# A change to a kernel

A Trainium2 kernel in raw Bass. Each change is traced through the code before it is run; then its result is given, and at the end why.

## The inputs

From the reference program:

~~~python
D_MODEL = 2048
BATCH = 1
SEQ = 256
DEPTH = 2
D_MIX = D_MODEL
D_POOL = D_MIX // 2
POOL_WINDOWS = (2, 4, 8, 16)
N_POOL_GROUPS = len(POOL_WINDOWS)
POOL_C = D_POOL // N_POOL_GROUPS
N_HEADS = 8
NOPE_DIM = 128
ROPE_DIM = 64
V_DIM = 128
D_ATT = N_HEADS * V_DIM
Q_LORA = D_MODEL // 4
KV_LORA = D_MODEL // 4
ROPE_THETA = 10000.0
Q_BLOCK = 128
D_IN = D_POOL + Q_LORA + KV_LORA + ROPE_DIM
D_FF = 5632
CONV_W = 3
PLE_DIM = 256
EPS = 1e-6
kernel_name = 'hybrid_pool_mla_convffn_ple'
_drawn_inputs = setup_inputs
def setup_inputs(seed: int = 0) -> dict:
    key = jax.random.key(seed)
    ks = jax.random.split(key, 24)
    f32 = jnp.float32
    def nrm(k, shape, fan_in):
        return jax.random.normal(k, shape, f32) * (fan_in ** -0.5)
    def gain(k, shape):
        return 1.0 + 0.02 * jax.random.normal(k, shape, f32)
    return {
        'x': jax.random.normal(ks[0], (BATCH, SEQ, D_MODEL), f32),
        'p': jax.random.normal(ks[1], (DEPTH, BATCH, SEQ, PLE_DIM), f32),
        'positions': jnp.broadcast_to(jnp.arange(SEQ, dtype=jnp.int32), (BATCH, SEQ)),
        'norm_mix_g': gain(ks[2], (DEPTH, D_MODEL)),
        'w_in': nrm(ks[3], (DEPTH, D_MODEL, D_IN), D_MODEL),
        'pool_w': nrm(ks[4], (DEPTH, N_POOL_GROUPS, POOL_C, POOL_C), POOL_C),
        'pool_scale': gain(ks[5], (DEPTH, D_POOL)),
        'q_norm_g': gain(ks[6], (DEPTH, Q_LORA)),
        'w_uq': nrm(ks[7], (DEPTH, Q_LORA, N_HEADS * (NOPE_DIM + ROPE_DIM)), Q_LORA),
        'kv_norm_g': gain(ks[8], (DEPTH, KV_LORA)),
        'w_ukv': nrm(ks[9], (DEPTH, KV_LORA, N_HEADS * (NOPE_DIM + V_DIM)), KV_LORA),
        'w_out': nrm(ks[10], (DEPTH, D_MIX, D_MODEL), D_MIX),
        'norm_ffn_g': gain(ks[11], (DEPTH, D_MODEL)),
        'w_up': nrm(ks[12], (DEPTH, D_MODEL, 2 * D_FF), D_MODEL),
        'conv_w': nrm(ks[13], (DEPTH, CONV_W, D_FF), CONV_W),
        'conv_b': 0.01 * jax.random.normal(ks[14], (DEPTH, D_FF), f32),
        'w_down': nrm(ks[15], (DEPTH, D_FF, D_MODEL), D_FF),
        'norm_ple_g': gain(ks[16], (DEPTH, D_MODEL)),
        'w_ple': nrm(ks[17], (DEPTH, PLE_DIM, D_MODEL), PLE_DIM),
        'w_ple_gate': nrm(ks[18], (DEPTH, D_MODEL, D_MODEL), D_MODEL),
        'final_norm_g': gain(ks[19], (D_MODEL,)),
    }
def setup_inputs(seed=0):
    import zlib
    import numpy as np
    out = dict(_drawn_inputs(seed))
    spreads = {}
    factors = {'norm_mix_g': 3.844,
     'pool_scale': 3.944,
     'q_norm_g': 8.0,
     'kv_norm_g': 8.0,
     'norm_ffn_g': 3.499,
     'conv_b': 8.0,
     'norm_ple_g': 8.0,
     'final_norm_g': 2.917}
    for name, (base, spread) in spreads.items():
        noise = np.random.default_rng([zlib.crc32(name.encode()), seed]).standard_normal(out[name].shape)
        drawn = base * np.exp(spread * noise) if base else spread * noise
        out[name] = __import__('jax').numpy.asarray(drawn.astype(out[name].dtype))
    for name, factor in factors.items():
        out[name] = (out[name] * factor).astype(out[name].dtype)
    return out
~~~

## The kernel

This version passes the check below. Parts that the changes do not touch are left out, as marked.

~~~python
from contextlib import ExitStack
import numpy as np
import concourse.bass as bass
from concourse import mybir
P = 128
F32 = mybir.dt.float32
F32R = mybir.dt.float32r
I32 = mybir.dt.int32
ACT = mybir.ActivationFunctionType
ALU = mybir.AluOpType
POOL_WINDOWS = (2, 4, 8, 16)
HEADS, NOPE, ROPE, VDIM = 8, 128, 64, 128
# ... lines 13 to 20 left out
POOL_SETUP = 44 + 4 * len(POOL_WINDOWS) + 4 * len(POOL_WINDOWS)
DVE_REDUCED = 18
BLK = 512
LATE = (6, 6, 4)
T_BANKS = 4
# ... lines 26 to 85 left out
def build(nc, x, p, positions, norm_mix_g, w_in, pool_w, pool_scale, q_norm_g, w_uq, kv_norm_g, w_ukv,
          w_out, norm_ffn_g, w_up, conv_w, conv_b, w_down, norm_ple_g, w_ple, w_ple_gate, final_norm_g, out):
    L, D, _ = w_in.shape
    S = x.shape[1]
# ... lines 90 to 93 left out
    TT = S // P
    plan = layer_plan(D, D_FF)
    N_BLK, UNITS, KT = plan["n_blk"], plan["units"], plan["kt"]
    CH, BL, JB = plan["chunk"], plan["block"], plan["job"]
# ... lines 98 to 102 left out
    SCALE = float(NOPE + ROPE) ** -0.5
# ... lines 104 to 120 left out
    POOL_S = 3 * KT
# ... lines 122 to 128 left out
    with ExitStack() as ctx:
        def sb(name, shape, dt=F32, scope=ctx):
            return scope.enter_context(nc.sbuf_tensor(name, shape, dt))
        def sem(name):
            return ctx.enter_context(nc.semaphore(name))
        sumsq = sb("sumsq", [P, TT, N_BLK])
        sumsq_lat = sb("sumsq_lat", [P, 2, TT])
        rstds = sb("rstds", [P, 6, TT])
        rstd = {n: rstds[:, i, :] for i, n in enumerate(("mix", "q", "kv", "ffn", "ple", "final"))}
        band_lo = sb("band_lo", [P, len(POOL_WINDOWS), 16], F32R)
# ... lines 139 to 144 left out
        h = sb("h", [P, TT, D])
        ident = sb("ident", [P, P])
        mask = sb("mask", [P, 2 * P])
        band_hi = sb("band_hi", [P, len(POOL_WINDOWS), 3 * P], F32R)
# ... lines 149 to 152 left out
        prm_all = sb("prm_all", [P, L + 1, N_PRM])
        prm = prm_all[:, L, :]
        part = sb("part", [P, TT, 2])
        mean = sb("mean", [P, TT])
        consts = sb("consts", [P, 5, TT])
        C_D, C_LORA, C_EPS, C_POWER, C_HALF = range(5)
        soft = sb("soft", [P, 4, 2, TT])
        mx, nmx, psums, prec = (soft[:, i] for i in range(4))
# ... lines 161 to 166 stand in the diff
            pos_f = sb("pos_f", [P, TT], scope=scope)
            inv_freq = sb("inv_freq", [P, ROPE // 2], scope=scope)
            ang = sb("ang", [P, TT, ROPE // 2], scope=scope)
            turns = sb("turns", [P, 2, TT, ROPE // 2], scope=scope)
            red = sb("red", [P, 2, TT, ROPE // 2], scope=scope)
            table_word = sb("table_word", [P, 1], scope=scope)
        with ExitStack() as scope:
            with ExitStack() as early:
                lat = sb("lat", [P, 2, TT, BLK], scope=early)
                kr_tok = sb("kr_tok", [P, TT, P], scope=early)
                kr_in = sb("kr_in", [P, TT, ROPE], scope=early)
                kr_tmp = sb("kr_tmp", [P, 2, TT, ROPE // 2], scope=early)
                sq_lat = sb("sq_lat", [P, TT, BLK], scope=early)
            with ExitStack() as early:
# ... lines 181 to 190 left out
        with ExitStack() as scope:
# ... lines 192 to 199 left out
            sq_h = sb("sq_h", [P, TT, BLK], mybir.dt.bfloat16, scope=scope)
        with ExitStack() as scope:
            pw = sb("pw", [P, 2, TT, 2 * BLK], scope=scope)
            sg = sb("sg", [P, 2, TT, BLK], scope=scope)
        with ExitStack() as scope:
            fin_g = sb("fin_g", [P, D], scope=scope)
        acc = [ctx.enter_context(nc.psum_tensor(f"acc{i}", [P, 2, BLK], F32)) for i in range(2)]
        tps = ctx.enter_context(nc.psum_tensor("tps", [P, T_BANKS, BLK], F32))
# ... lines 208 to 215 left out
        acc_free = [sem(f"acc_free{i}") for i in range(2)]
# ... lines 217 to 226 left out
        stored = sem("stored")
# ... lines 228 to 232 left out
        h_ready = sem("h_ready")
        sq_done = sem("sq_done")
        sq_lat_done = sem("sq_lat_done")
        rstd_step = sem("rstd_step")
        rstd_done = sem("rstd_done")
# ... lines 238 to 271 left out
        fin_done = sem("fin_done")
        fin_gained = sem("fin_gained")
        fin_wide = sem("fin_wide")
        first_rows = sem("first_rows")
        h_part = sem("h_part")
# ... lines 277 to 281 left out
        SQ = N_BLK - 1
# ... lines 283 to 288 left out
        def block_ready(eng, l, b, v=None):
            base = l * (2 * CHUNKS) if v is None else l * (2 * CHUNKS) + v * UNIT_HALVES
            eng.wait_ge(w_used, base + (HALF_SLOTS + LAST[b] + 1))
# ... lines 292 to 302 left out
        def _(sp):
            def load(l, c, pieces):
                slot = c % RAW_SLOTS
                sp.wait_ge(lo_done, 2 * CHUNKS * l + 2 * c + 2)
                sp.sem_inc(slot_seen, 1)
                src, width, shape = pieces
                dst = raw[:, slot, 0:width]
                if shape is not None:
                    dst = dst.rearrange("p (a b) -> p a b", b=shape)
                sp.dma_start(dst, src).then_inc(raw_landed[slot], 16)
            def load_first(l):
                sp.wait_ge(lo_done, 2 * CHUNKS * l + 2)
                sp.sem_inc(slot_seen, 1)
# ... lines 316 to 327 left out
            for l in range(L):
# ... lines 329 to 364 left out
                def load_at(l, c, before, pieces):
                    slot = c % RAW_SLOTS
                    sp.wait_ge(lo_done, 2 * CHUNKS * l + 2 * before + 2 * c + 2)
                    sp.sem_inc(slot_seen, 1)
                    src, width, shape = pieces
                    sp.dma_start(raw[:, slot, 0:width].rearrange("p (a b) -> p a b", b=shape),
                                 src).then_inc(raw_landed[slot], 16)
                c = gate_up(l, 0, c)
                with sp.Fori(1, UNITS) as u:
# ... lines 374 to 387 left out
                    load(l, c, (rows(w_ple, l, 0, 2, i * 2 * BLK, 2 * BLK), CHUNK, 2 * BLK))
                    c += 1
                    for j in (2 * i, 2 * i + 1):
                        for k in range(KT // 4):
                            load(l, c, square(w_ple_gate, l, k, j * BLK))
                            c += 1
# ... lines 394 to 404 stand in the diff
            n = [0]
            def step(ins):
                n[0] += 1
                ins.then_inc(pool_setup, 1)
            def after():
                pool.wait_ge(pool_setup, n[0])
            step(pool.memset(ident[:, :], 0.0))
            step(pool.memset(mask[:, :], 0.0))
            for i, value in enumerate((1.0 / D, 1.0 / LORA, EPS, -0.5, 0.5)):
                step(pool.memset(consts[:, i, :], value))
            step(pool.iota(inv_cnt[:, :], [[1, 16]], base=1, channel_multiplier=0,
                           allow_small_or_imprecise_dtypes=True))
            after()
            step(pool.affine_select(out=ident[:, :], in_=ident[:, :], compare_op=ALU.not_equal, fill=1.0,
                                    base=0, pattern=[[-1, P]], channel_multiplier=1))
            step(pool.affine_select(out=mask[:, P:2 * P], in_=mask[:, P:2 * P], compare_op=ALU.is_ge,
                                    fill=MASKED, base=0, pattern=[[-1, P]], channel_multiplier=1))
            for i in range(ROPE // 2):
                f = np.float32(1.0) / np.power(np.float32(THETA), np.float32(2 * i) / np.float32(ROPE))
                step(pool.memset(inv_freq[:, i:i + 1], float(f)))
            for g, w in enumerate(POOL_WINDOWS):
                step(pool.memset(band[:, g, :], 1.0 / w))
            after()
            pool.wait_ge(dve_setup, 1)
            for g, w in enumerate(POOL_WINDOWS):
                step(pool.tensor_copy(band[:, g, 0:w], inv_cnt[:, 0:w]))
            after()
            for g, w in enumerate(POOL_WINDOWS):
                for c0, cn in ((0, 2 * P), (2 * P, P)):
                    b = band[:, g, c0:c0 + cn]
                    step(pool.affine_select(out=b, in_=b, compare_op=ALU.is_ge, fill=0.0, base=0,
                                            pattern=[[1, cn]], channel_multiplier=-1))
                    after()
# ... lines 438 to 448 stand in the diff
                conv_landed, 16)
            pool.dma_start(rows_c[1][0:FKT], conv_w[:, 2].rearrange("l (k p) -> k l p", p=P)).then_inc(conv_landed, 16)
            pool.dma_start(rows_c[1][FKT:2 * FKT], conv_b.rearrange("l (k p) -> k l p", p=P)).then_inc(
                conv_landed, 16)
# ... lines 453 to 463 stand in the diff
                if src.shape[-1] == N_BLK and len(src.shape) == 3:
                    pool.tensor_tensor(part[:, :, :], src[:, :, 0:2], src[:, :, 2:4], ALU.add).then_inc(rstd_step, 1)
                    pool.wait_ge(rstd_step, step0 + 1)
                    pool.tensor_tensor(mean[:, :], part[:, :, 0], part[:, :, 1], ALU.add).then_inc(rstd_step, 1)
                    pool.wait_ge(rstd_step, step0 + 2)
                    k, src = 2, mean[:, :]
                pool.tensor_tensor(mean[:, :], src, consts[:, n_terms, :], ALU.mult).then_inc(rstd_step, 1)
                pool.wait_ge(rstd_step, step0 + k + 1)
                pool.tensor_tensor(mean[:, :], mean[:, :], consts[:, C_EPS, :], ALU.add).then_inc(rstd_step, 1)
                pool.wait_ge(rstd_step, step0 + k + 2)
                ins = pool.tensor_tensor(dst[:, :], mean[:, :], consts[:, C_POWER, :], ALU.pow)
                if halved:
                    ins.then_inc(rstd_step, 1)
                    pool.wait_ge(rstd_step, step0 + k + 3)
                    ins = pool.tensor_tensor(dst[:, :], dst[:, :], consts[:, C_HALF, :], ALU.mult)
                ins.then_inc(rstd_done, 1)
# ... lines 480 to 490 stand in the diff
                factor(5 * l + 3, sumsq[:, :, :], rstd["ffn"], C_D, STEPS * l + 8)
                block_ready(pool, l, BL["ffn"])
                pool.dma_start(p_tok[:, :, :], p_v[bass.ds(l, 1)].rearrange("l p t n -> p (l t) n")).then_inc(
                    p_landed, 16)
                pool.wait_ge(g_hi, UNITS * l + UNITS)
                pool.tensor_tensor(xa[1][:, 0:4, :], conv[:, :, :], xa[0][:, 0:4, :].bitcast(F32),
                                   ALU.subtract).then_inc(g_lo, 1)
                pool.wait_ge(sq_done, TT * (3 * N_BLK * l + SQ + 2 * N_BLK + 2))
                factor(5 * l + 4, sumsq[:, :, :], rstd["ple"], C_D, STEPS * l + 12, halved=True)
            pool.wait_ge(h_ready, 3 * N_BLK * L + 2)
            pool.dma_start(fin_g[:, :], final_norm_g.rearrange("(o n) -> o n", o=1).broadcast_to([P, D])).then_inc(
                fin_landed, 16)
            pool.wait_ge(fin_landed, 16)
            pool.wait_ge(h_ready, 3 * N_BLK * L + 3)
            pool.wait_ge(lo_done, 2 * CHUNKS * L + 2 * RAW_SLOTS)
            for t in range(TT):
                pool.tensor_tensor(h_g[:, t, :], h[:, t, 0:2 * BLK], fin_g[:, 0:2 * BLK], ALU.mult).then_inc(
                    fin_gained, 1)
            pool.wait_ge(rstd_done, 5 * L + 1)
            pool.wait_ge(sq_done, TT * (3 * N_BLK * L + SQ + 1))
            k = STEPS * L
            for dst, a, b, op in ((part[:, :, 0], sumsq[:, :, 0], sumsq[:, :, 1], ALU.add),
                                  (part[:, :, 1], part[:, :, 0], sumsq[:, :, 2], ALU.add),
                                  (part[:, :, 0], part[:, :, 1], consts[:, C_D, :], ALU.mult),
                                  (part[:, :, 1], part[:, :, 0], consts[:, C_EPS, :], ALU.add)):
# ... lines 516 to 529 stand in the diff
            act.dma_start(rows_g[0:KT], norm_mix_g.rearrange("l (k p) -> k l p", p=P)).then_inc(mix_landed, 16)
            load_x(act, 0)
            for i, g in ((1, norm_ffn_g), (2, norm_ple_g)):
                act.dma_start(rows_g[KT * i:KT * (i + 1)], g.rearrange("l (k p) -> k l p", p=P)).then_inc(
                    rows_landed, 16)
            act.dma_start(rows_g[POOL_S:POOL_S + PKT], pool_scale.rearrange("l (k p) -> k l p", p=P)).then_inc(
                rows_landed, 16)
            def split(l, m):
# ... lines 538 to 545 left out
                copy(w_hi[:, half_of(m), 0:n], raw[:, c % RAW_SLOTS, at:at + n], ACT.Copy).then_inc(hi_done, 1)
            def steps(l, a, b):
                for m in range(a, b):
                    if l * (2 * CHUNKS) + m + AHEAD < L * (2 * CHUNKS):
                        split(l, m + AHEAD)
            act.sem_inc(sq_done, TT)
            def gained(l, job, dst, kt, gain, done):
                act.wait_ge(t_ready, turned(l, job))
                for i in range(2):
                    ins = copy(dst[0][:, kt + i, :], tps[:, job % T_BANKS, i * S:(i + 1) * S], ACT.Copy,
                               scale=scalar_of(gain + i))
# ... lines 557 to 565 left out
            def angles():
                act.wait_ge(dve_setup, DVE_REDUCED)
                copy(sin[:, :, :], red[:, 0], ACT.Sin).then_inc(act_setup, 1)
                copy(cos[:, :, :], red[:, 1], ACT.Sin).then_inc(act_setup, 1)
                copy(table_word[:, :], inv_freq[:, 0:1], ACT.Tanh)
            def squares(l, j, number):
                if number != 0:
                    act.wait_ge(h_ready, 3 * N_BLK * l + N_BLK + number)
                for t in range(TT):
                    if number == 0 and t == 0:
                        act.wait_ge(h_part, l + 1)
                    elif number == 0:
                        act.wait_ge(h_ready, 3 * N_BLK * l + N_BLK)
# ... lines 579 to 584 stand in the diff
                if l > 0:
                    act.wait_ge(prm_ready, l + 2)
                def x_squares(j):
                    if l == 0:
                        act.wait_ge(x_landed[j], 16)
                    if l == 0 or j == N_BLK - 1:
                        squares(l, j, j - N_BLK + 1)
# ... lines 592 to 609 left out
                def latent(i):
                    b = BL["cq"] + 2 * i
                    block_ready(act, l, b)
                    if i == 0:
                        act.wait_ge(rstd_done, 5 * l + 2)
                        for t in range(TT):
                            copy(lat[:, i, t, :], acc[b % 2][:, t, :], ACT.Copy,
                                 scale=rstd["mix"][:, t:t + 1]).then_inc(acc_free[b % 2], 1)
                    else:
                        for t in range(TT):
                            copy(kr_in[:, t, :], acc[b % 2][:, t, KVR:LW], ACT.Copy,
                                 scale=rstd["mix"][:, t:t + 1]).then_inc(kr_out, 1)
                        for t in range(TT):
                            copy(lat[:, i, t, LW:LORA], acc[b % 2][:, t, 0:KVR], ACT.Copy,
                                 scale=rstd["mix"][:, t:t + 1]).then_inc(acc_free[b % 2], 1)
                    for t in range(TT):
                        act.wait_ge(acc_free[b % 2], BLOCKS * l + 2 * (b // 2 + 1) + t + 1)
                        if i == 1:
                            act.wait_ge(sq_lat_done, 2 * TT * l + t + 1)
                        copy(sq_lat[:, t, :], lat[:, i, t, :], ACT.Square,
                             accum_out=sumsq_lat[:, i, t:t + 1]).then_inc(sq_lat_done, 1)
# ... lines 631 to 640 left out
                for t in range(TT):
                    copy(lat[:, 1, t, 0:LW], acc[b % 2][:, t, 0:LW], ACT.Copy,
                         scale=rstd["mix"][:, t:t + 1]).then_inc(acc_free[b % 2], 1)
# ... lines 644 to 648 left out
                copy(k_hi[:, :], bank, ACT.Copy).then_inc(kr_hi, 1)
# ... lines 650 to 652 left out
                def pooled(i):
                    b = BL["pool"] + i
                    block_ready(act, l, b)
                    for t in range(TT):
                        copy(up_[0][:, t, :], acc[b % 2][:, t, :], ACT.Copy,
                             scale=rstd["mix"][:, t:t + 1]).then_inc(upool_hi, 1)
# ... lines 659 to 687 left out
                for i in range(2):
# ... lines 689 to 692 left out
                    copy(q_both[ROPE:P, 2 * i:2 * i + 2, 1, :], pair[ROPE:P], ACT.Copy).then_inc(qr_hi, 1)
# ... lines 694 to 703 left out
                def pool_rows(n):
                    b = BL["poolw"] + n
                    block_ready(act, l, b)
                    for k in range(4):
                        kt = 4 * n + k
                        copy(xb[0][:, kt, :], acc[b % 2][:, k // 2, (k % 2) * S:(k % 2 + 1) * S], ACT.Copy,
                             scale=scalar_of(POOL_S + kt)).then_inc(ypool_hi, 1)
                for i in range(HEADS + 2):
# ... lines 712 to 715 left out
                    if i >= 2:
                        act.wait_ge(t_ready, turned(l, JY[i - 2]))
                        copy(xb[0][:, PKT + i - 2, :], tps[:, JY[i - 2] % T_BANKS, 0:S], ACT.Copy).then_inc(y_hi, 1)
                    if 1 <= i <= HEADS:
                        act.wait_ge(t_ready, turned(l, JT[i - 1]))
                        copy(pt[0][:, :], tps[:, JT[i - 1] % T_BANKS, 0:3 * P], ACT.Copy).then_inc(pt_hi, 1)
                    if i < HEADS:
                        act.wait_ge(s_ready, HEADS * l + i + 1)
                        copy(prob[:, i % 2, 0:P], prob[:, i % 2, 0:P], ACT.Exp, bias=nmx[:, i % 2, 0:1],
                             scale=SCALE, accum_out=psums[:, i % 2, 0:1])
                        copy(prob[:, i % 2, P:3 * P], prob[:, i % 2, P:3 * P], ACT.Exp, bias=nmx[:, i % 2, 1:2],
                             scale=SCALE, accum_out=psums[:, i % 2, 1:2]).then_inc(e_done, 1)
# ... lines 728 to 757 left out
                def unit(l, u, v, with_down):
# ... lines 759 to 763 left out
                    if with_down:
# ... lines 765 to 767 left out
                        copy(gt[0][:, :, :], conv[:, :, :], ACT.Copy).then_inc(g_hi, 1)
                    go(2, 9)
                    for k in range(2):
                        block_ready(act, l, b0 + k, v)
                        copy(gate_f[:, 2 * k:2 * k + 2, :], acc[k][:, :, S:2 * S], ACT.Copy).then_inc(gate_lo, 1)
                    go(9, 13)
                    act.wait_ge(conv_done, UNITS * l + u + 1)
                    copy(gate_f[:, :, :], conv[:, :, :], ACT.Tanh, scale=0.5).then_inc(tanh_done, 1)
# ... lines 776 to 778 left out
                    copy(up_f[:, :, :], tps[:, :, S:2 * S], ACT.Copy).then_inc(up_lo, 1)
# ... lines 780 to 785 left out
                copy(xa[0][:, 0:4, :], conv[:, :, :], ACT.Copy).then_inc(g_hi, 1)
# ... lines 787 to 792 left out
                copy(ppt[0][:, :, :].rearrange("p a b -> p (a b)"), tps[:, JB["p"] % T_BANKS, :], ACT.Copy).then_inc(
# ... lines 794 to 796 left out
                def pw_out(i):
                    for k in range(2):
                        b = BL["ple"] + 4 * i + k
                        if k == 0:
                            act.wait_ge(pair_ready, 5 * l + 4 + i)
                        else:
                            block_ready(act, l, b)
                        for t in range(TT):
                            copy(pw[:, i, t, k * BLK:(k + 1) * BLK], acc[b % 2][:, t, :], ACT.Copy).then_inc(
                                acc_free[b % 2], 1)
                def gate_tanh(j):
                    b = BL["ple"] + 2 + j + 2 * (j // 2)
                    if j < N_BLK - 1:
                        block_ready(act, l, b)
                    if j == 0:
                        act.wait_ge(rstd_done, 5 * l + 6)
# ... lines 813 to 824 stand in the diff
                    steps(l, d0 + 3 + 2 * j, d0 + 5 + 2 * j)
                squares(l, 3, 2 * N_BLK)
                steps(l, d0 + 9, e0 + 2)
                pw_out(0)
                ple_job(3)
                steps(l, e0 + 2, e0 + 12)
                gate_tanh(0)
                steps(l, e0 + 12, e0 + 20)
                gate_tanh(1)
                pw_out(1)
                steps(l, e0 + 20, e0 + 22)
                squares(l + 1, 0, 1 - N_BLK)
                steps(l, e0 + 22, e0 + 26)
                squares(l + 1, 1, 2 - N_BLK)
                steps(l, e0 + 26, e0 + 30)
                gate_tanh(2)
                steps(l, e0 + 30, e0 + 34)
                if l < L - 1:
                    act.wait_ge(prm_ready, l + 3)
                    for i in range(4):
# ... lines 845 to 854 stand in the diff
                act.dma_start(out.rearrange("o (t p) n -> p (o t) n", p=P)[:, t, 0:2 * BLK], h_g[:, t, :]).then_inc(
                    stored, 16)
        @block.vector
        def _(dve):
            n = [0]
            def step(ins):
                n[0] += 1
                ins.then_inc(dve_setup, 1)
            def after():
                dve.wait_ge(dve_setup, n[0])
            dve.sem_inc(h_ready, N_BLK)
            dve.sem_inc(h_part, 1)
            dve.sem_inc(lo_done, 2 * RAW_SLOTS)
            dve.sem_inc(acc_free[0], 2)
            dve.sem_inc(t_done, T_BANKS)
            dve.wait_ge(pool_setup, 8)
            step(dve.reciprocal(inv_cnt[:, :], inv_cnt[:, :]))
            step(dve.memset(k_lo[ROPE:P, 0, :].bitcast(F32), 0.0))
            step(dve.memset(k_lo[0:ROPE, 1, :].bitcast(F32), 0.0))
            dve.wait_ge(prm_t, 1)
            dve.tensor_copy(prm[:, 0:KT], acc[1][:, 0, 0:KT]).then_inc(prm_ready, 1)
            dve.wait_ge(prm_ready, 1)
            def split(l, m, v=None):
# ... lines 878 to 885 left out
                dve.tensor_tensor(w_lo[:, half_of(m), 0:n], raw[:, c % RAW_SLOTS, at:at + n],
                                  w_hi[:, half_of(m), 0:n].bitcast(F32), ALU.subtract).then_inc(lo_done, 1)
# ... lines 888 to 895 left out
            def gained(l, job, dst, kt, gain, hi_sem, value):
# ... lines 897 to 938 left out
            def all_gains():
# ... lines 940 to 943 left out
                dve.sem_inc(acc_free[1], 2)
                dve.wait_ge(lat_landed, 16 * 2)
                dve.tensor_copy(prm[:, KT:N_PRM], prm_all[:, 0, KT:N_PRM]).then_inc(prm_ready, 1)
            for l in range(L):
# ... lines 948 to 965 left out
                def latent(i):
                    dve.wait_ge(rstd_done, 5 * l + 3 + i)
# ... lines 968 to 985 left out
                dve.tensor_tensor(kr_tmp[:, 1], x1, sin[:, :, :], ALU.mult).then_inc(kr_step, 1)
                dve.wait_ge(kr_step, 3 * l + 1)
                dve.tensor_tensor(o1, o1, kr_tmp[:, 0], ALU.subtract)
                dve.tensor_tensor(o2, o2, kr_tmp[:, 1], ALU.add).then_inc(kr_step, 1)
# ... lines 990 to 1001 left out
                def pooled(i):
                    b = BL["pool"] + i
                    for t in range(TT):
                        dve.wait_ge(upool_hi, 2 * TT * l + TT * i + t + 1)
                        lo(up_[1][:, t, :], acc[b % 2][:, t, :], up_[0][:, t, :],
                           rstd["mix"][:, t:t + 1]).then_inc(acc_free[b % 2], 1)
# ... lines 1008 to 1022 left out
                for t in range(TT):
# ... lines 1024 to 1030 left out
                    dve.tensor_tensor(tmp[0], q2, st, ALU.mult).then_inc(qr_step, 1)
                    dve.tensor_tensor(o2, q2, ct, ALU.mult)
                    dve.tensor_tensor(tmp[1], q1, st, ALU.mult).then_inc(acc_free[b % 2], 1)
                    dve.wait_ge(qr_step, 3 * TT * l + 3 * t + 1)
                    dve.tensor_tensor(o1, o1, tmp[0], ALU.subtract).then_inc(qr_step, 1)
                    dve.wait_ge(acc_free[b % 2], BLOCKS * l + 2 * (b // 2 + 1) + t + 1)
                    dve.tensor_tensor(o2, o2, tmp[1], ALU.add).then_inc(qr_step, 1)
# ... lines 1038 to 1063 left out
                for i in range(2):
                    b = BL["v"] + i
                    for t in range(TT):
                        dve.wait_ge(v_hi, 4 * l + 2 * i + t + 1)
                        lo(v[1][:, t, i * BLK:(i + 1) * BLK], acc[b % 2][:, t, :],
                           v[0][:, t, i * BLK:(i + 1) * BLK]).then_inc(acc_free[b % 2], 1)
                steps(l, 48, 50)
                def pool_rows(n):
                    b = BL["poolw"] + n
                    for i in range(4):
# ... lines 1074 to 1078 left out
                        if i % 2:
                            ins.then_inc(acc_free[b % 2], 1)
                for i in range(HEADS + 2):
                    k = i % 2
                    if i < HEADS:
# ... lines 1084 to 1088 left out
                        dve.tensor_tensor_reduce(prob[:, k, P:3 * P], bank[:, P:3 * P], mask[:, :], 1.0, MASKED,
                                                 ALU.add, ALU.max, mx[:, k, 1:2]).then_inc(t_done, 1)
                        dve.wait_ge(t_done, JOBS * l + JS[i] + 1 + T_BANKS)
                        dve.tensor_scalar(nmx[:, k, :], mx[:, k, :], -SCALE, None, ALU.mult).then_inc(s_ready, 1)
# ... lines 1093 to 1103 left out
                    if i < HEADS:
# ... lines 1105 to 1108 left out
                        dve.tensor_scalar(prob[:, k, P:3 * P], prob[:, k, P:3 * P], prec[:, k, 1:2], None,
                                          ALU.mult).then_inc(p_norm, 1)
# ... lines 1111 to 1115 left out
                def add_block(l, b, j, v, finished):
                    block_ready(dve, l, b, v)
                    for t in range(TT):
                        hb = h[:, t, j * BLK:(j + 1) * BLK]
                        dve.tensor_tensor(hb, acc[b % 2][:, t, :], hb, ALU.add).then_inc(acc_free[b % 2], 1)
                    if finished:
                        dve.wait_ge(acc_free[b % 2], BLOCKS * l + 2 * (b // 2 + 2))
                        dve.sem_inc(h_ready, 1)
# ... lines 1124 to 1142 left out
                def unit(l, u, vv, with_down):
                    m0 = 2 * CH["ffn"] + (16 if with_down else 0)
                    b0 = BL["ffn"] + (2 if with_down else 0)
                    c0 = 8 * UNITS * l + 8 * u
# ... lines 1147 to 1151 left out
                    def rows_spread():
                        dve.wait_ge(rstd_done, 5 * l + 5)
# ... lines 1154 to 1176 left out
                    for k in range(2):
                        dve.wait_ge(gate_lo, 2 * UNITS * l + 2 * u + (k + 1))
                        dve.tensor_tensor(gate_f[:, 2 * k:2 * k + 2, :], acc[k][:, :, 0:S], gate_f[:, 2 * k:2 * k + 2, :],
                                          ALU.add).then_inc(gate_step, 1)
                        dve.wait_ge(gate_step, 3 * UNITS * l + 3 * u + (k + 1))
                        dve.sem_inc(acc_free[k], 2)
                    go(9, 10)
                    dve.tensor_tensor(gate_f[:, :, :], *by_row(gate_f[:, :, :]), ALU.mult).then_inc(gate_step, 1)
                    go(10, 11)
                    dve.wait_ge(gate_step, 3 * UNITS * l + 3 * u + 3)
                    for ft in range(4):
                        dve.tensor_scalar(conv[:, ft, :], gate_f[:, ft, :], tap(2, ft),
                                          prm[:, bass.ds(4 * u + (BIAS + ft), 1)], ALU.mult,
                                          ALU.add).then_inc(conv_step, 1)
                    go(11, 12)
                    for ft in range(4):
                        dve.wait_ge(conv_step, c0 + (ft + 1))
                        dve.scalar_tensor_tensor(conv[:, ft, 1:S], gate_f[:, ft, 0:S - 1], tap(1, ft), conv[:, ft, 1:S],
                                                 ALU.mult, ALU.add).then_inc(conv_step, 1)
                    go(12, 13)
                    for ft in range(4):
                        dve.wait_ge(conv_step, c0 + (4 + ft + 1))
# ... lines 1199 to 1203 left out
                    dve.scalar_tensor_tensor(conv[:, :, :], gate_f[:, :, :], 1.0, conv[:, :, :], ALU.add,
                                             ALU.mult).then_inc(silu_done, 1)
                    go(15, 16)
                    dve.wait_ge(silu_done, 2 * UNITS * l + 2 * u + 1)
                    dve.tensor_tensor(conv[:, :, :], *by_row(conv[:, :, :]), ALU.mult).then_inc(silu_done, 1)
                    def gated():
                        dve.wait_ge(up_lo, UNITS * l + u + 1)
                        dve.tensor_tensor(up_f[:, :, :], tps[:, :, 0:S], up_f[:, :, :], ALU.add).then_inc(up_done, 1)
# ... lines 1212 to 1214 left out
                        dve.scalar_tensor_tensor(conv[:, :, :], up_f[:, :, :], 0.5, conv[:, :, :], ALU.mult,
                                                 ALU.mult).then_inc(g_done, 1)
                    def add_down(j):
# ... lines 1218 to 1221 left out
                        for t in range(TT):
                            hb = h[:, t, j * BLK:(j + 1) * BLK]
                            dve.tensor_tensor(hb, tps[:, 2 * (j - 2) + t, :], hb, ALU.add).then_inc(t_done, 1)
# ... lines 1225 to 1256 left out
                def gate(j):
                    b = BL["ple"] + 2 + j + 2 * (j // 2)
                    if j < N_BLK - 1:
                        dve.wait_ge(acc_free[b % 2], BLOCKS * l + 2 * (b // 2 + 2))
                    if j % 2 == 0:
                        bp = BL["ple"] + 4 * (j // 2) + 1
                        dve.wait_ge(acc_free[bp % 2], BLOCKS * l + 2 * (bp // 2 + 2))
                    pj = slice((j % 2) * BLK, (j % 2 + 1) * BLK)
                    def opened(t):
                        sgt = sg[:, j % 2, t, :]
                        dve.scalar_tensor_tensor(sgt, sgt, 1.0, pw[:, j // 2, t, pj], ALU.add,
                                                 ALU.mult).then_inc(ple_step, 1)
                    def added(t):
                        hb = h[:, t, j * BLK:(j + 1) * BLK]
                        dve.wait_ge(ple_step, TT * N_BLK * l + TT * j + t + 1)
                        return dve.scalar_tensor_tensor(hb, sg[:, j % 2, t, :], 0.5, hb, ALU.mult, ALU.add)
# ... lines 1273 to 1277 left out
                    else:
                        for t in range(TT):
                            dve.wait_ge(acc_free[b % 2], BLOCKS * l + (2 * (b // 2 + 1) + t + 1))
                            opened(t)
                            ins = added(t)
                            if t < TT - 1:
                                ins.then_inc(h_part, 1)
                    ins.then_inc(h_ready, 1)
# ... lines 1286 to 1291 left out
                steps(l, e0 + 30, e0 + 34)
                if l < L - 1:
                    dve.tensor_copy(prm, prm_all[:, l + 1, :]).then_inc(prm_ready, 1)
                    dve.wait_ge(prm_ready, l + 3)
                    for i in range(4):
                        mix_job(l + 1, i)
# ... lines 1298 to 1307 stand in the diff
        @block.tensor
        def _(pe):
            pe.sem_inc(w_used, HALF_SLOTS)
            pe.wait_ge(pool_setup, 9)
            for _ in range(WARM):
                pe.transpose(tps[:, T_BANKS - 1, 0:P], ident[:, :], ident[:, :])
            pe.wait_ge(mix_landed, 16)
            pe.transpose(acc[1][:, 0, 0:KT], rows_g[0:KT, 0, :], ident[0:KT, 0:KT]).then_inc(prm_t, 1)
            def three(dst, a_hi, a_lo, b_hi, b_lo, first, last):
                pe.matmul(dst, a_hi, b_hi, start=first, stop=False)
                pe.matmul(dst, a_lo, b_hi, start=False, stop=False)
                return pe.matmul(dst, a_hi, b_lo, start=False, stop=last)
# ... lines 1320 to 1324 left out
            def free_acc(l, b, v=None):
                if v is None:
                    pe.wait_ge(acc_free[b % 2], BLOCKS * l + 2 * (b // 2 + 1))
                else:
                    pe.wait_ge(acc_free[b % 2], BLOCKS * l + ACC_UNIT * v + 2 * (b // 2 + 1))
            def square_half(l, m, b, x, kt, first, last, v=None):
# ... lines 1331 to 1333 left out
                for k in range(2):
                    cols = slice(k * BLK, (k + 1) * BLK)
# ... lines 1336 to 1348 left out
            def block_split(l, b, v=None):
                if v is None:
                    pe.wait_ge(acc_free[b % 2], BLOCKS * l + 2 * (b // 2 + 2))
                else:
                    pe.wait_ge(acc_free[b % 2], BLOCKS * l + ACC_UNIT * v + 2 * (b // 2 + 2))
            def turn(l, job, tiles, v=None):
                bank = new_job(l, job, v)
                for t in range(TT):
                    for i in range(2):
                        ins = pe.transpose(bank[:, i * S + t * P:i * S + (t + 1) * P], tiles(t, i), ident[:, :])
# ... lines 1359 to 1364 left out
            def turn_gains():
# ... lines 1366 to 1368 left out
                for l in range(L):
                    pe.transpose(acc[1][:, l, 0:ROWS_G], rows_g[:, l, :], ident[0:ROWS_G, 0:ROWS_G])
                    pe.transpose(acc[1][:, l, TAP[0]:TAP[2]], rows_c[0][:, l, :], ident[0:2 * FKT, 0:2 * FKT])
                    ins = pe.transpose(acc[1][:, l, TAP[2]:G_Q], rows_c[1][:, l, :], ident[0:2 * FKT, 0:2 * FKT])
                ins.then_inc(prm_t, 1)
            for l in range(L):
                m, b = 0, BL["cq"]
                if l == 0:
                    for k in range(KT // 2):
                        jobs_split(l, JB["mix"] + k)
                        square_halves(l, m, b, xa, k, k + 1)
                        if k < 6:
# ... lines 1381 to 1387 stand in the diff
                        for k in (2 * i, 2 * i + 1):
                            jobs_split(l, JB["mix"] + k)
                            square_halves(l, m, b, xa, k, k + 1)
                        if i < 2:
                            pe.wait_ge(h_ready, 3 * N_BLK * l + i + 3)
                            turn_h(l, JB["mix"], 4 + 2 * i)
                            turn_h(l, JB["mix"], 5 + 2 * i)
                def late_half(i, blk):
# ... lines 1396 to 1401 left out
                    for k in range(kt, kt + nk):
                        cols = slice((k - kt) * LW, (k - kt + 1) * LW)
                        for t in range(TT):
                            tok = slice(t * P, (t + 1) * P)
                            ins = three(acc[b % 2][:, t, 0:LW], xa[0][:, k, tok], xa[1][:, k, tok], hi[:, cols],
# ... lines 1407 to 1429 left out
                def diffs(i):
                    if i == 0:
                        pe.wait_ge(pool_setup, POOL_SETUP)
# ... lines 1433 to 1464 left out
                def by_feature(m, b, lat_t):
                    parts = []
                    for n in range(2):
                        free_acc(l, b + n)
                        for i in range(2):
                            for k in range(LKT):
# ... lines 1471 to 1473 left out
                                for bank in range(2):
                                    dst = acc[(b + n) % 2][:, bank, i * S:(i + 1) * S]
# ... lines 1476 to 1509 left out
                def scores(i):
                    bank = new_job(l, JS[i]) if i > 0 else tps[:, JS[0] % T_BANKS]
                    for t in range(TT):
                        tok = slice(t * P, (t + 1) * P)
                        nk = (t + 1) * P
                        dst = bank[:, t * P:t * P + nk]
# ... lines 1516 to 1536 left out
                def pool_out(i):
# ... lines 1538 to 1540 left out
                    for g in range(2):
                        for n in range(2):
                            dst = acc[b % 2][:, g, n * S:(n + 1) * S]
# ... lines 1544 to 1568 left out
                for j in range(2):
                    for k in range(4):
# ... lines 1571 to 1576 left out
                        if j == 1 and k == 1:
                            pe.wait_ge(h_ready, 3 * N_BLK * l + N_BLK + 1)
# ... lines 1579 to 1581 left out
                pe.wait_ge(h_ready, 3 * N_BLK * l + N_BLK + 2)
# ... lines 1583 to 1587 left out
                pe.wait_ge(h_ready, 3 * N_BLK * l + N_BLK + 3)
# ... lines 1589 to 1591 left out
                def down(m, b, g, v=None, job=None):
                    for i in range(2):
# ... lines 1594 to 1596 left out
                        for k in range(2):
                            cols = slice(k * BLK, (k + 1) * BLK)
                            for t in range(TT):
                                tok = slice(t * P, (t + 1) * P)
                                ft = 2 * i + k
                                if job is None:
                                    dst = acc[b % 2][:, t, :]
                                elif ft == 0:
                                    dst = new_job(l, job + t, v)
                                else:
                                    dst = tps[:, (job + t) % T_BANKS]
# ... lines 1608 to 1611 left out
                def by_rows(m, bank, a, z, v, cautious=False):
                    for i in range(a, z):
                        hi, lo = halves(l, m + i, v)
                        def wide(ns):
                            for k in range(2):
                                for n in ns:
                                    kt = 2 * i + k
                                    dst = bank(n, kt == 0)
# ... lines 1620 to 1641 left out
                def unit(u, v, with_down):
# ... lines 1643 to 1653 left out
                    else:
                        by_rows(m0, gate_bank, 0, 2, v, True)
                        pe.wait_ge(h_ready, 3 * N_BLK * l + N_BLK + 4)
# ... lines 1657 to 1679 left out
                for j in range(N_BLK):
                    for i in down(m + 2 * j, b + j, xa):
# ... lines 1682 to 1684 left out
                        elif i == 0:
                            pe.wait_ge(h_ready, 3 * N_BLK * l + N_BLK + N_BLK + j)
                            turn_h(l, JB["ple_norm"], 2 * j - 2)
                            turn_h(l, JB["ple_norm"], 2 * j - 1)
                def last_rows(m, b):
                    for t in range(TT):
# ... lines 1691 to 1700 left out
                        if t == 0:
                            ins.then_inc(first_rows, 1)
                m, b = 2 * CH["ple"], BL["ple"]
                jobs_split(l, JB["p"])
                for i in range(2):
# ... lines 1706 to 1722 left out
                    if i == 0:
                        pe.wait_ge(h_ready, 3 * N_BLK * l + N_BLK + 2 * N_BLK)
# ... lines 1725 to 1727 left out
                    for j in range(2):
                        if i == 1 and j == 1:
                            square_halves(l, m, b, xb, 0, 5)
                            if l < L - 1:
                                pe.wait_ge(h_ready, 3 * N_BLK * (l + 1) + 2)
# ... lines 1733 to 1757 left out
~~~

## The check

Each version is built for the chip and then run in the instruction-level simulator with its race detector on. The run must end, and the outputs must be finite and agree with the reference within bounds. A version can fail by a data race, a semaphore race, a deadlock, NaN or inf, wrong values, a read of memory that it has not written, or a refusal by the build. The simulator fills memory that was never written with NaN and refuses most reads of bytes that still belong to an earlier tile.

## Change 1, to the kernel above

~~~diff
--- before.py
+++ after.py
@@ -161,6 +161,7 @@
         with ExitStack() as scope:
             rows_g = sb("rows_g", [ROWS_G, L, P], scope=scope)
             rows_c = [sb(f"rows_c{i}", [2 * FKT, L, P], scope=scope) for i in range(2)]
+            sb("below_band", [P, 3328], scope=scope)
             band = sb("band", [P, len(POOL_WINDOWS), 3 * P], scope=scope)
             inv_cnt = sb("inv_cnt", [P, 16], scope=scope)
             pos_i = sb("pos_i", [P, TT], I32, scope=scope)
@@ -394,11 +395,9 @@
                 assert c == CHUNKS
             o_v = out.rearrange("o (t p) n -> p (o t) n", p=P)
             for t in range(TT):
-                sp.wait_ge(fin_done, t + 1)
-                sp.dma_start(o_v[:, t, 2 * BLK:3 * BLK], h[:, t, 2 * BLK:3 * BLK]).then_inc(stored, 16)
-            for t in range(TT):
-                sp.wait_ge(fin_done, TT + t + 1)
-                sp.dma_start(o_v[:, t, 3 * BLK:D], h[:, t, 3 * BLK:D]).then_inc(stored, 16)
+                for j in range(2, N_BLK):
+                    sp.wait_ge(fin_done, (N_BLK - 2) * t + j - 1)
+                    sp.dma_start(o_v[:, t, j * BLK:(j + 1) * BLK], h[:, t, j * BLK:(j + 1) * BLK]).then_inc(stored, 16)
             sp.wait_ge(stored, 16 * 3 * TT)
         @block.gpsimd
         def _(pool):
@@ -438,11 +437,6 @@
                     step(pool.affine_select(out=b, in_=b, compare_op=ALU.is_ge, fill=0.0, base=w - 1,
                                             pattern=[[-1, cn]], channel_multiplier=1))
             after()
-            for g in range(len(POOL_WINDOWS)):
-                for c0 in (0, 2 * P):
-                    step(pool.tensor_tensor(band[:, g, c0:c0 + P], band[:, g, c0:c0 + P], ident[:, :],
-                                            ALU.subtract))
-            after()
             with nc.allow_non_contiguous_dma(reason="256 positions, once"):
                 pool.dma_start(pos_i[:, :], positions.rearrange("o (t p) -> p (o t)", p=P)).then_inc(pos_landed, 16)
             pool.dma_start(rows_c[0][:, :, :], conv_w[:, 0:2].rearrange("l t (k p) -> (t k) l p", p=P)).then_inc(
@@ -453,11 +447,17 @@
             for c0, g in ((G_Q, q_norm_g), (G_KV, kv_norm_g)):
                 pool.dma_start(prm_all[:, 0:L, c0:c0 + LKT], g.rearrange("l (p k) -> p l k", k=LKT)).then_inc(
                     lat_landed, 16)
-            step(pool.tensor_copy(band_hi[:, :, :], band[:, :, :]))
-            after()
-            step(pool.tensor_tensor(band_lo[:, :, :], band[:, :, 0:16], band_hi[:, :, 0:16].bitcast(F32),
-                                    ALU.subtract))
-            assert n[0] == POOL_SETUP
+            def band_parts():
+                for g in range(len(POOL_WINDOWS)):
+                    for c0 in (0, 2 * P):
+                        step(pool.tensor_tensor(band[:, g, c0:c0 + P], band[:, g, c0:c0 + P], ident[:, :],
+                                                ALU.subtract))
+                after()
+                step(pool.tensor_copy(band_hi[:, :, :], band[:, :, :]))
+                after()
+                step(pool.tensor_tensor(band_lo[:, :, :], band[:, :, 0:16], band_hi[:, :, 0:16].bitcast(F32),
+                                        ALU.subtract))
+                assert n[0] == POOL_SETUP
             def factor(done, src, dst, n_terms, step0, halved=False):
                 k = 0
                 pool.wait_ge(rstd_done, done + 1)
@@ -480,11 +480,13 @@
             STEPS = 4 + 2 + 2 + 4 + 5
             p_v = p.rearrange("l o (t p) n -> l p (o t) n", p=P)
             pool.sem_inc(rstd_done, 1)
-            with pool.Fori(0, L) as l:
+            for l in range(L):
                 pool.wait_ge(sq_done, TT * (3 * N_BLK * l + SQ + 2))
                 factor(5 * l + 0, sumsq[:, :, :], rstd["mix"], C_D, STEPS * l)
                 pool.wait_ge(sq_lat_done, 2 * TT * l + TT)
                 factor(5 * l + 1, sumsq_lat[:, 0, :], rstd["q"], C_LORA, STEPS * l + 4)
+                if l == 0:
+                    band_parts()
                 pool.wait_ge(sq_lat_done, 2 * TT * l + 2 * TT)
                 factor(5 * l + 2, sumsq_lat[:, 1, :], rstd["kv"], C_LORA, STEPS * l + 6)
                 pool.wait_ge(sq_done, TT * (3 * N_BLK * l + SQ + N_BLK + 2))
@@ -516,14 +518,16 @@
                 pool.tensor_tensor(dst, a, b, op).then_inc(rstd_step, 1)
                 k += 1
                 pool.wait_ge(rstd_step, k)
-            pool.wait_ge(sq_done, TT * (3 * N_BLK * L + SQ + 2))
-            for dst, a, b, op in ((mean[:, :], sumsq[:, :, 3], consts[:, C_D, :], ALU.mult),
-                                  (part[:, :, 0], mean[:, :], part[:, :, 1], ALU.add)):
-                pool.tensor_tensor(dst, a, b, op).then_inc(rstd_step, 1)
-                k += 1
-                pool.wait_ge(rstd_step, k)
-            pool.tensor_tensor(rstd["final"][:, :], part[:, :, 0], consts[:, C_POWER, :], ALU.pow).then_inc(
-                rstd_done, 1)
+            for t in range(TT):
+                pool.wait_ge(sq_done, TT * (3 * N_BLK * L + SQ + 1) + t + 1)
+                one = slice(t, t + 1)
+                for dst, a, b, op in ((mean[:, one], sumsq[:, one, 3], consts[:, C_D, one], ALU.mult),
+                                      (part[:, one, 0], mean[:, one], part[:, one, 1], ALU.add)):
+                    pool.tensor_tensor(dst, a, b, op).then_inc(rstd_step, 1)
+                    k += 1
+                    pool.wait_ge(rstd_step, k)
+                pool.tensor_tensor(rstd["final"][:, one], part[:, one, 0], consts[:, C_POWER, one], ALU.pow).then_inc(
+                    rstd_done, 1)
         @block.scalar
         def _(act):
             copy = nc.scalar.activation
@@ -579,6 +583,15 @@
                     act.wait_ge(sq_done, TT * (3 * N_BLK * l + SQ + number) + t + 1)
                     copy(sq_h[:, t, :], h[:, t, j * BLK:(j + 1) * BLK], ACT.Square,
                          accum_out=sumsq[:, t, j:j + 1]).then_inc(sq_done, 1)
+            def last_tanh(l, t):
+                b = BL["ple"] + 2 * N_BLK - 1
+                if t == 0:
+                    act.wait_ge(first_rows, l + 1)
+                    act.wait_ge(h_ready, 3 * N_BLK * l + N_BLK + 2 * N_BLK + N_BLK - 2)
+                else:
+                    block_ready(act, l, b)
+                copy(sg[:, 1, t, :], acc[b % 2][:, t, :], ACT.Tanh, scale=rstd["ple"][:, t:t + 1]).then_inc(
+                    acc_free[b % 2], 1)
             def whole(l, b, bank, dst, done):
                 copy(dst, acc[b % 2][:, bank, :], ACT.Copy).then_inc(done, 1)
             for l in range(L):
@@ -813,12 +826,11 @@
                     if j >= 2:
                         act.wait_ge(h_ready, 3 * N_BLK * l + N_BLK + 2 * N_BLK + j - 1)
                     for t in range(TT):
-                        if j == N_BLK - 1 and t == 0:
-                            act.wait_ge(first_rows, l + 1)
-                        elif j == N_BLK - 1:
-                            block_ready(act, l, b)
-                        copy(sg[:, j % 2, t, :], acc[b % 2][:, t, :], ACT.Tanh,
-                             scale=rstd["ple"][:, t:t + 1]).then_inc(acc_free[b % 2], 1)
+                        if j == N_BLK - 1:
+                            last_tanh(l, t)
+                        else:
+                            copy(sg[:, j % 2, t, :], acc[b % 2][:, t, :], ACT.Tanh,
+                                 scale=rstd["ple"][:, t:t + 1]).then_inc(acc_free[b % 2], 1)
                 for j in range(N_BLK - 1):
                     squares(l, j, N_BLK + j + 1)
                     ple_job(j)
@@ -845,10 +857,20 @@
                         mix_job(l + 1, i)
                 steps(l, e0 + 34, e0 + 36)
                 squares(l + 1, 2, 3 - N_BLK)
-                gate_tanh(3)
-            squares(L, N_BLK - 1, 0)
-            act.wait_ge(rstd_done, 5 * L + 2)
+                if l < L - 1:
+                    gate_tanh(3)
+            def last_square(t):
+                if t == 0:
+                    act.wait_ge(h_part, L + 1)
+                else:
+                    act.wait_ge(h_ready, 3 * N_BLK * L + N_BLK)
+                act.wait_ge(sq_done, TT * (3 * N_BLK * L + SQ) + t + 1)
+                copy(sq_h[:, t, :], h[:, t, SQ * BLK:D], ACT.Square, accum_out=sumsq[:, t, SQ:SQ + 1]).then_inc(
+                    sq_done, 1)
             for t in range(TT):
+                last_tanh(L - 1, t)
+                last_square(t)
+                act.wait_ge(rstd_done, 5 * L + 2 + t)
                 act.wait_ge(fin_gained, t + 1)
                 copy(h_g[:, t, :], h_g[:, t, :], ACT.Copy, scale=rstd["final"][:, t:t + 1]).then_inc(fin_wide, 1)
                 act.wait_ge(fin_wide, t + 1)
@@ -1298,10 +1320,10 @@
                 steps(l, e0 + 34, e0 + 36)
                 gate(3)
             dve.wait_ge(fin_landed, 16)
-            dve.wait_ge(rstd_done, 5 * L + 2)
             dve.wait_ge(h_ready, 3 * N_BLK * L + N_BLK)
-            for j in range(2, N_BLK):
-                for t in range(TT):
+            for t in range(TT):
+                dve.wait_ge(rstd_done, 5 * L + 2 + t)
+                for j in range(2, N_BLK):
                     hb = h[:, t, j * BLK:(j + 1) * BLK]
                     dve.scalar_tensor_tensor(hb, hb, rstd["final"][:, t:t + 1], fin_g[:, j * BLK:(j + 1) * BLK],
                                              ALU.mult, ALU.mult).then_inc(fin_done, 1)
@@ -1381,7 +1403,7 @@
                             if k % 2 == 0:
                                 pe.wait_ge(x_landed[k // 2 + 1], 16)
                             turn_h(l, JB["mix"], 2 + k)
-                        if k == 5:
+                        if k == 6:
                             turn_gains()
                 else:
                     for i in range(4):
~~~

### Trace

1. Hunks in order.
 a. SBUF: `below_band` [P, 3328] is added in the setup scope; `band`, `inv_cnt`, `pos_*`, `inv_freq`, `ang`, `turns`, `red`, `table_word` move up.
 b. SP final stores: t outer, j inner, on `fin_done` and `stored`.
 c. Pool: the eight ident subtractions, `band_hi` and `band_lo` move into `band_parts()`, called in layer 0 after the q factor; `Fori` becomes a Python loop.
 d. Pool final statistic: per t, on `mean`, `part`, `rstd["final"]`, `rstd_step`, `rstd_done`.
 e. ACT: `last_tanh`, `last_square`; the last layer's last gate tanh interleaves with the final square and scale.
 f. DVE final gains: t outer, on `rstd_done`, `fin_done`.
 g. PE: `turn_gains()` at k == 6 instead of 5.

2. Space. The setup scope holds rows_g 1024 + rows_c 2048 + below_band 13312 + band 6144 + inv_cnt 64 + pos 16 + inv_freq 128 + ang 256 + turns 512 + red 512 + word 4 = 24020 bytes, below 24.1 KiB with padding. The sibling scope with `pw` (2·2·1024·4 = 16384) and `sg` (8192) already needs 24576 bytes. If these scopes start at the same address, as their nesting shows, the peak does not rise. `below_band` is never read, so no NaN comes from it.

3. Band lifetime. `band` is now read after ACT has written `lat` and `sq_lat`. Do they overlap? `band` covers offsets 16384 to 22528. The first early group is lat 8192 + kr_tok 1024 + kr_in 512 + kr_tmp 512 + sq_lat 4096 = 14336 bytes. It ends below `band`, so the latent writes that precede `band_parts` miss it. At the old offset 3072, `lat` would have hit it. The second early group (lines 181 to 190) is left out; whether one of its tensors covers 16384 to 22528 and is written before `band_parts` ends cannot be settled. `up_` is the one to worry about, since `pooled` waits only for its own matmuls; its place is unseen.

4. `band_parts` counts. Setup steps: 8 + 2 + 32 + 4 + 4 + 16 = 66; subtractions 8, copy 1, last subtraction 1 make 76. POOL_SETUP = 44 + 16 + 16 = 76, so the assert holds; the Python loop with `if l == 0` runs it once. The affine selects are closed by `after()` before the DMAs; the subtractions are closed by `after()` before the copy, and the copy before `band_lo`. The Trainium skill's GPSIMD page says consecutive Pool instructions are no barrier between cores; these waits cover it.

5. Does anything needed by `band_parts` wait for it? The reader is PE, `pe.wait_ge(pool_setup, POOL_SETUP)` in `diffs(0)`. Pool gets there after `sq_lat_done` 2, which ACT gives after block cq. The following kv factor needs only `sq_lat_done` 4. The printed DVE wait is `pool_setup` 8 and PE's other wait is 9. No printed cycle appears; the waits of the DVE angle code are left out.

6. Python loop on Pool. `factor(5 * l + ..)`, `block_ready` and `bass.ds(l, 1)` take integers as well as a loop value; the counts are those of the loop form. STEPS = 17 per layer is untouched because `band_parts` increments `pool_setup`, not `rstd_step`.

7. PE `turn_gains`. `if k < 6:` stands at the same depth, and k runs 0 to 7 (KT//2 = 8), so k == 6 is reached once. At k = 5 PE has already issued turn 7. Could DVE stand in `all_gains` before it finishes job 6, while PE waits in `jobs_split` for job 6? The call site lies in 948 to 965, which are left out, so this is open. If `all_gains` follows job 6 or later, PE reaches `turn_gains` without a cycle. `rows_g` is overwritten by `lat` only after block cq completes; PE matmuls complete in program order, and turn_gains still precedes the block's last matmul at k = 7. The DMAs for `rows_c` are issued before Pool enters its layer loop, so the transposes have their data source in time.

8. Final square. ACT seeds `sq_done` with 2. The former final wait was TT·(24 + 3 + 2) = 58, so 56 increments stand before the last pair. `last_square(0)` waits 2·27 + 1 = 55 and t = 1 waits 56, the former values of `squares(L, 3, 0)`; they order the reuse of `sq_h[:, t]`. They raise the count to 57 and 58. Pool waits 2·28 + t + 1 = 57 and 58. These match.

9. Pool final statistic. Before it `part[:, :, 1]` holds the three-block mean plus eps, closed by `rstd_step`. For each t the slices are [P, 1] on both inputs and the output, all SBUF. The product writes `mean[:, t]`, waits, the sum writes `part[:, t, 0]`, waits, then the power follows. k keeps rising, so t = 1 uses new values. `rstd_done` is 1 + 5L = 11 before, then 12 and 13; ACT and DVE wait `5 * L + 2 + t` = 12, 13. Pool's write of column 1 touches no byte of column 0 that ACT and DVE read.

10. `last_tanh`. b = BL["ple"] + 7, equal to the old 2 + 3 + 2 + BL. At t = 0 it waits `first_rows` l + 1 and `h_ready` + N_BLK − 2, the same value as `j - 1` at j = 3, which protects `sg[:, 1]` from gate 1's reader. At t = 1 `block_ready` covers the bank that PE was still writing; bank 0 at t = 0 is a different PSUM bank. `rstd["ple"]` was waited for by gate_tanh(0). In layer 0 the path still goes through `gate_tanh(3)`; the h_ready wait merely repeats.

11. Is there a cycle at the tail? ACT: tanh(0), then `h_part` L + 1 = 3. DVE gate(3) gets acc_free from tanh(0), opens t = 0 and increments `h_part` (1 + 2 = 3). ACT squares, `sq_done` 57; Pool, which needed `h_ready` 27 from gate(2) and the finished splits, gives `rstd_done` 12. ACT scales h_g, with `fin_gained` already given by Pool before its statistic, and stores. Then tanh(1) releases DVE's opened(1), which gives `h_ready` 28 = 3·4·2 + 4, and last_square(1) follows. DVE stands waiting for tanh(1) meanwhile, but nothing ACT waits for at t = 0 needs DVE's t = 1. No cycle.

12. DVE final gains overwrite `h[:, 0, 1536:2048]`, which last_square(0) reads. DVE waits `rstd_done` 12, which follows sq_done 57; for t = 1, 13 follows 58. `h` columns 0 to 1023, read by Pool, are not written here.

13. SP. DVE's `fin_done` order is (0,2)=1, (0,3)=2, (1,2)=3, (1,3)=4; SP's `2t + j - 1` gives 1, 2, 3, 4. Four SP stores and two ACT stores raise `stored` to 96 = 16·3·2.

14. Weighing. The tail is consistent in every count, and no certain fault was found. The riskiest new access is the late read of `band` beside reused SBUF; `sb("below_band", [P, 3328], scope=scope)` closes it against the first early group, while lines 181 to 190 leave a possible data race. Next comes a possible deadlock over the moved `turn_gains`, resting on unseen lines. The forecast is that the version passes.

Verdict before the run: it passes the check (chance of passing: 75 in 100).

### Result

The version passed the check. It also gave the right result on a Trainium2 chip.

## Why change 1 passed

A near version read memory that it had not written, or went out of bounds:

~~~text
RuntimeError: Attempt to read data for sbuf tensor pos_i (id: 33) accessed memory that's potentially conflicting with
  - lat (line 131, 
~~~

From that version to this one:

~~~diff
--- before.py
+++ after.py
@@ -162,4 +162,6 @@
             rows_g = sb("rows_g", [ROWS_G, L, P], scope=scope)
             rows_c = [sb(f"rows_c{i}", [2 * FKT, L, P], scope=scope) for i in range(2)]
+            sb("below_band", [P, 3328], scope=scope)
+            band = sb("band", [P, len(POOL_WINDOWS), 3 * P], scope=scope)
             inv_cnt = sb("inv_cnt", [P, 16], scope=scope)
             pos_i = sb("pos_i", [P, TT], I32, scope=scope)
@@ -170,6 +172,4 @@
             red = sb("red", [P, 2, TT, ROPE // 2], scope=scope)
             table_word = sb("table_word", [P, 1], scope=scope)
-            sb("below_band", [P, 2560], scope=scope)
-            band = sb("band", [P, len(POOL_WINDOWS), 3 * P], scope=scope)
         with ExitStack() as scope:
             with ExitStack() as early:
~~~

In this version the setup scratch shares bytes with the scopes opened after it, so a setup tensor is safe only if no later tensor at its offset is written between its own write and its last read, or if it lies outside that tensor. That rule follows from the nested scopes and the message.

Taking sibling scopes to start at one address, `rows_g` and `rows_c` end at 3072 bytes and `sb("below_band", [P, 3328], scope=scope)` adds 13312. So `band` starts at 16384, and `inv_cnt`, `pos_i`, `pos_f` and the angle tensors follow from 22528. The first early group (`lat`, `kr_tok`, `kr_in`, `kr_tmp`, `sq_lat`) ends at 14336, below all of them. `band_parts()`, which now runs after ACT's first latent writes, therefore reads a `band` that `lat` and `sq_lat` cannot touch.

The near version put the filler and `band` after `table_word`. There `band` started at 14804 (counted without padding), already clear of 14336, but `inv_cnt` lay at 3072 and `pos_i` at 3136, inside `lat` (0 to 8192). The message, cut short as printed, names `pos_i` and `lat`. The access that read `pos_i` is in left-out lines, likely DVE's conversion to `pos_f`. In the kernel before the change `band` filled 3072 to 9216 and `pos_i` lay at 9280, past `lat` and in `kr_in`'s bytes, which ACT writes only in `latent(1)`.

The trace in hindsight. The forecast was right. Step 3 decided it: `band` at 16384 to 22528 lies above the 14336 bytes of the first early group. Step 3 checked `band` alone; the place of `band` ahead of them also keeps `pos_i` and its neighbours above `lat`, and the near run shows that this mattered. The pass settles, for the simulator, the doubts about the second early group (step 3), the unseen DVE waits (step 5) and the place of `all_gains` (step 7), all of which rested on left-out lines; the chip run gave the right result too.

To carry over. When a filler or reordering moves a scratch tensor in a scope whose bytes later tensors reuse, recompute the offset of every tensor in that scope, not only of the one the filler is meant to protect.
